# A change to a kernel

A Trainium2 kernel in raw Bass. Each change is traced through the code before it is run; then its result is given, and at the end why.

## The inputs

From the reference program:

~~~python
D_MODEL = 1024
BATCH = 1
SEQ = 512
DEPTH = 2
GRID_W = 64
CTX_LEN = 256
E_CONV = 768
CONV_WIDTH = 31
E_FOURIER = 512
FOURIER_GROUPS = 4
E_REC = 768
REC_HEADS = 6
REC_KEY = E_REC // REC_HEADS
REC_VAL = E_REC // REC_HEADS
CHUNK = 32
N_BRANCH = 3
EPS = 1e-6
K_MAX = 1.0 - 1e-6
_SPLIT_SIZES = (E_CONV, E_CONV, E_CONV,
                E_FOURIER, E_FOURIER,
                E_REC, E_REC, E_REC, E_REC, E_REC,
                N_BRANCH * D_MODEL)
D_IN = 3 * E_CONV + 2 * E_FOURIER + 5 * E_REC + N_BRANCH * D_MODEL
kernel_name = "hybrid_conv_fourier_hgrn2_dit_block"
_drawn_inputs = setup_inputs
def setup_inputs(seed: int = 0) -> dict:
    key = jax.random.key(seed)
    ks = jax.random.split(key, 24)
    def nrm(k, shape, scale):
        return jax.random.normal(k, shape, jnp.float32) * scale
    return {
        "x": nrm(ks[0], (BATCH, SEQ, D_MODEL), 1.0),
        "c": nrm(ks[1], (BATCH, D_MODEL), 1.0),
        "ctx": nrm(ks[2], (BATCH, CTX_LEN, D_MODEL), 1.0),
        "c_ctx": nrm(ks[3], (D_MODEL,), 1.0),
        "w_ada": nrm(ks[4], (DEPTH, D_MODEL, 3 * D_MODEL), 0.5 * D_MODEL ** -0.5),
        "b_ada": nrm(ks[5], (DEPTH, 3 * D_MODEL), 0.02),
        "norm_g": 1.0 + nrm(ks[6], (DEPTH, D_MODEL), 0.02),
        "w_in": nrm(ks[7], (DEPTH, D_MODEL, D_IN), D_MODEL ** -0.5),
        "conv_w": nrm(ks[8], (DEPTH, CONV_WIDTH, 1, E_CONV), CONV_WIDTH ** -0.5),
        "conv_b": nrm(ks[9], (DEPTH, E_CONV), 0.02),
        "conv_ln_g": 1.0 + nrm(ks[10], (DEPTH, E_CONV), 0.02),
        "conv_ln_b": nrm(ks[11], (DEPTH, E_CONV), 0.02),
        "rec_lb": nrm(ks[12], (2, DEPTH, E_REC), 0.5),
        "rec_norm_g": 1.0 + nrm(ks[13], (DEPTH, E_REC), 0.02),
        "w_pa": nrm(ks[14], (DEPTH, E_CONV, D_MODEL), E_CONV ** -0.5),
        "w_pb": nrm(ks[15], (DEPTH, E_FOURIER, D_MODEL), E_FOURIER ** -0.5),
        "w_pc": nrm(ks[16], (DEPTH, E_REC, D_MODEL), E_REC ** -0.5),
        "w_out": nrm(ks[17], (DEPTH, D_MODEL, D_MODEL), D_MODEL ** -0.5),
        "final_g": 1.0 + nrm(ks[18], (D_MODEL,), 0.02),
    }
def setup_inputs(seed=0):
    import zlib
    import numpy as np
    out = dict(_drawn_inputs(seed))
    spreads = {}
    factors = {'ctx': 8.0,
     'c_ctx': 8.0,
     'b_ada': 3.797,
     'norm_g': 7.487,
     'conv_b': 8.0,
     'conv_ln_g': 21.452,
     'conv_ln_b': 23.277,
     'rec_lb': 2.737,
     'rec_norm_g': 8.0,
     'final_g': 8.497}
    for name, (base, spread) in spreads.items():
        noise = np.random.default_rng([zlib.crc32(name.encode()), seed]).standard_normal(out[name].shape)
        drawn = base * np.exp(spread * noise) if base else spread * noise
        out[name] = __import__('jax').numpy.asarray(drawn.astype(out[name].dtype))
    for name, factor in factors.items():
        out[name] = (out[name] * factor).astype(out[name].dtype)
    return out
~~~

## The kernel

This version passes the check below. Parts that the changes do not touch are left out, as marked.

~~~python
from contextlib import ExitStack
import numpy as np
import concourse.bass as bass
from concourse import mybir
P = 128
D_MODEL = 1024
DEPTH = 2
NX = 512
NCTX = 256
T_ALL = NX + NCTX
GRID_W = 64
E_CONV = 768
E_FOURIER = 512
E_REC = 768
# ... lines 15 to 18 left out
KD = D_MODEL // P
JC = E_CONV // P
GF = E_FOURIER // P
HR = E_REC // P
CHUNK = 128
SUB = 32
LEVELS = [0, 1, 2, 4, 8, 16, 32, 64]
NLEV = len(LEVELS)
NMASK = 6
NMIX = 5
# ... lines 29 to 34 left out
VPL = 242
V_NORM, V_BADA, V_CW, V_CB, V_LG, V_LB, V_RG = 0, 8, 32, 218, 224, 230, 236
# ... lines 37 to 39 left out
NVEC = V_CC + 2 * KD
# ... lines 41 to 46 stand in the diff
N_B, N_PB, N_R, N_CZ, N_C, N_PC, N_PA, N_O = 2 * GF, 2 * KD, 4 * HR, HR, 5 * JC, 2 * (KD - JC), 2 * KD, KD
U_B = 0
# ... lines 49 to 52 left out
U_PC = U_C + N_C
U_PA = U_PC + N_PC
U_O = U_PA + N_PA
N_UNITS = U_O + N_O
KB, KC_, KA = E_FOURIER // P, E_REC // P, E_CONV // P
def build(nc, x_in, pos_in, vec_in, const_in, mask_in, dft_in, w_b, w_r, w_cz, w_c, w_g, w_pa, w_pb, w_pc, w_o, w_ada, out):
    ctx = ExitStack()
    with ctx:
        def sb(name, shape, dt=F32):
            return ctx.enter_context(nc.sbuf_tensor(name, shape, dt))
        def sem(name):
            return ctx.enter_context(nc.semaphore(name))
# ... lines 65 to 69 left out
        vec = sb("vec", [P, NVEC])
        const = sb("const", [P, NCONST])
        masks = sb("masks", [P, NMASK, SUB], I32)
        onecol = sb("onecol", [P, 64])
# ... lines 74 to 82 left out
        stc = sb("stc", [P, 192])
# ... lines 84 to 86 left out
        ctx.enter_context(nc.sbuf_tensor("work_area", [P, WORK_KB * 256 + 8], F32))
        def at(name, kb, shape, dt=F32):
            t = nc.alloc_sbuf_tensor_at(name, shape, dt, offset=w0 + int(kb * 1024))
# ... lines 90 to 96 stand in the diff
        x = at("x", 24, [P, KD, T_ALL])
# ... lines 98 to 114 left out
        stq = at("stq", 30, [P, T_ALL])
        stv = at("stv", 33, [P, T_ALL])
        ff = at("ff", 36, [P, 2, T_ALL])
        qq = at("qq", 42, [P, 2, T_ALL])
        kk = at("kk", 48, [P, 2, T_ALL])
        ks = at("ks", 54, [P, T_ALL])
# ... lines 121 to 130 left out
        ot = at("ot", 80, [P, HR, T_ALL])
        km = at("km", 116, [P, 2, T_ALL])
        cz = at("cz", 98, [P, HR, T_ALL])
        ach = at("ach", 24, [P, JC, T_ALL], F32R)
        acl = at("acl", 42, [P, JC, T_ALL], F32R)
        sq_r = at("sq_r", 60, [P, 2, T_ALL])
        t1 = at("t1", 66, [P, 2, T_ALL])
        az = at("az", 60, [P, JC, T_ALL])
# ... lines 139 to 146 left out
        lu = at("lu", 102, [P, 2, T_ALL])
        tm = at("tm", 114, [P, 2, T_ALL])
# ... lines 149 to 157 left out
        aux = ctx.enter_context(nc.psum_tensor("aux", [P, 2048], F32))
        x_keep = nc.dram_tensor("x_keep", [P, KD, T_ALL], F32, kind="Internal").ap()
        raw_full = [sem("raw_full0"), sem("raw_full1")]
        vec_in_s, const_s, mask_s, x_s, pos_s, dft_s = [sem(n) for n in ("vec_loaded", "const_loaded", "masks_loaded", "x_loaded", "pos_loaded", "dft_loaded")]
# ... lines 162 to 164 left out
        unit_mm, unit_out = sem("unit_multiplied"), sem("unit_taken_out")
        setup, c_ready, lb_e, lb_r = sem("setup"), sem("c_sigmoid"), sem("lb_exp"), sem("c_silu_ready")
        x_ready, h_ready = sem("x_ready"), sem("h_ready")
        ada_mm, ada_rowed, ada_tmm, ada_t = sem("ada_rows_multiplied"), sem("ada_rows_out"), sem("ada_columns_multiplied"), sem("ada_ready")
        sq_ready, sq_used = sem("squares_ready"), sem("squares_summed")
        stat_mm, stat_v, stat_s, stat_r = sem("mean_summed"), sem("variance_ready"), sem("root_ready"), sem("scale_ready")
        bc_mm, bc_used = sem("scale_spread"), sem("spread_used")
        ht_ready, hf_ready = sem("normed_ready"), sem("modulated_ready")
        dft_h, dft_ready = sem("dft_rounded"), sem("dft_split")
# ... lines 174 to 182 stand in the diff
        dve_done, act_done = sem("dve_done"), sem("act_done")
        y_out = sem("output_ready")
        def rows(t, off_, *dims, p0=0, n=P):
            width = int(np.prod(t.shape[1:]))
            return bass.AP(t, p0 * width + off_, [[width, n], *[list(d) for d in dims]])
        def wait(e, s, v):
            if not (isinstance(v, int) and v <= 0):
                e.wait_ge(s, v)
# ... lines 191 to 193 left out
            def add(self, ins, s=None, v=None):
                if s is None:
                    self.n += 1
                    s, v = self.s, self.base + self.n
                self.signals.append((s, v))
                return ins.then_inc(s, 1)
            def all_but(self, lag=0):
                s, v = self.signals[-1 - lag]
                assert v is not None
                wait(self.e, s, v)
            def start(self, base):
                self.base, self.n, self.signals = base, 0, [(self.s, base), (self.s, base)]
        def tokens(l):
            return T_ALL if l == 0 else NX
# ... lines 208 to 211 left out
        def half0(l, u):
            return (l * N_UNITS + u) // 2
        class Unit:
            def __init__(self, half, k=0):
                self.half, self.slot = half + k // 2, k % 2
                self.n = self.half * 2 + self.slot
# ... lines 218 to 220 left out
        SQN = [8, 6, 0, 6, 8, 6, 0, 6, 8]
        BCN = [1, 6, 1, 1, 1, 6, 1, 1, 1]
        sq0 = [sum(SQN[:i]) for i in range(10)]
        bc0 = [sum(BCN[:i]) for i in range(10)]
        def fresh(i):
# ... lines 226 to 233 stand in the diff
            def load(u, src, first=False):
                n = src.shape[-1]
                if not first:
                    wait(sp, split, u.n - 1)
                sp.dma_start(raw[:, u.slot, 0:n], src).then_inc(raw_full[u.slot], 16)
# ... lines 239 to 245 stand in the diff
            for l in range(DEPTH):
# ... lines 247 to 277 left out
        def _(pool):
            def split_unit(u, n=1024):
                s = u.slot
                wait(pool, raw_full[s], u.half * 16 + 16)
                wait(pool, unit_mm, u.n - 1)
                pool.sem_inc(passed["pool"], 1)
                nc.gpsimd.tensor_scalar(whi[:, s, 0:n], raw[:, s, 0:n], 1.0, 0.0, ALU.mult, ALU.add).then_inc(rounded, 1)
                wait(pool, rounded, u.n + 1)
                nc.gpsimd.tensor_tensor(wlo[:, s, 0:n], raw[:, s, 0:n], whi[:, s, 0:n].bitcast(F32), ALU.subtract).then_inc(split, 1)
            for l in range(DEPTH):
# ... lines 288 to 299 left out
                with pool.Fori(0, JC // 2) as m:
                    for s in range(2):
                        for k in range(4):
                            split_unit(Unit(half0(l, U_C) + m * 5, 5 * s + k))
                        split_unit(Unit(half0(l, U_C) + m * 5, 5 * s + 4), KC_ * P)
# ... lines 305 to 311 stand in the diff
                    for k in range(2):
                        split_unit(Unit(half0(l, U_O) + d, k))
        @block.tensor
        def _(pe):
            def begin(u):
                wait(pe, split, u.n + 1)
                wait(pe, unit_out, u.n - 1)
            def part(u, t, kcs, nk=KD, rh=hh, rl=hl, ready=None):
                ins = None
                for kc in kcs:
                    if ready is not None:
                        wait(pe, ready[0], ready[1] + kc + 1)
                    for n, (a, b) in enumerate(((whi, rh), (whi, rl), (wlo, rh))):
                        for (c0, c1) in halves(t):
                            ins = nc.tensor.matmul(ps[u.slot][:, c0:c1], a[:, u.slot, kc * P:(kc + 1) * P], b[:, kc, c0:c1],
                                                   start=(kc == 0 and n == 0), stop=(kc == nk - 1 and n == 2))
                if nk - 1 in kcs:
                    ins.then_inc(unit_mm, 1)
            def unit(u, t, nk=KD, rh=hh, rl=hl, ready=None):
                begin(u)
                part(u, t, range(nk), nk, rh, rl, ready)
# ... lines 333 to 350 left out
            def sums(i, tiles, w, src, ready, col_of=lambda k: 0, squares=True):
                wait(pe, bc_used, bc0[i])
                for k in range(tiles):
                    wait(pe, ready[0], ready[1] + k + 1)
                    c = col_of(k)
                    for j in range(4):
                        ins = nc.tensor.matmul(aux[32 * j:32 * j + 32, 0:w], onecol[:, 32 - c:64 - c], src(k)[:, j * w:(j + 1) * w],
                                               start=(k == 0), stop=(k == tiles - 1))
                    if squares:
                        ins.then_inc(sq_used, 1)
                if not squares:
# ... lines 362 to 375 stand in the diff
                wait(pe, bulo, G + 1)
# ... lines 377 to 397 left out
            def recurrence(l, h, us):
# ... lines 399 to 401 left out
                A, B = 0, 1024
# ... lines 403 to 410 stand in the diff
                    elif n == 1:
                        wait(pe, vt_s, H + 1)
                    else:
                        wait(pe, lvl_used, H * (NLEV - 1) + n - 1)
                    for c in range(nch):
# ... lines 416 to 429 left out
                        else:
                            c0 = c * CHUNK
# ... lines 432 to 458 stand in the diff
                        wait(pe, sc_s, H + 1)
# ... lines 460 to 463 left out
                for d, order, o in ((0, FWD, B), (1, BWD, A)):
                    wait(pe, kt_s, 2 * H + 1 + d)
# ... lines 466 to 472 stand in the diff
                    terms = [(vt[:, c, :], sc[:, c, :])]
# ... lines 474 to 481 left out
            def merge(l, hb, nk, rh, rl, ready=None):
                t = tokens(l)
                unit(Unit(hb, 0), t)
                unit(Unit(hb, 1), t, nk, rh, rl, ready)
# ... lines 486 to 497 stand in the diff
                    unit(Unit(half0(l, U_B) + g, 0), t)
# ... lines 499 to 513 left out
                unit(Unit(half0(l, U_CZ), 4), t)
                wait(pe, o_out, (l + 1) * HR)
# ... lines 516 to 531 stand in the diff
                spread_rows(i0 + 2, 0, w, sta, (stat_v, i0 + 3))
                unit(Unit(half0(l, U_PC) + 1, 0), t)
                wait(pe, bc_used, bc0[i0 + 2] + 1)
                sums(i0 + 3, JC, w, lambda k: sq_l[:, k % 2, :], (sq_ready, sq0[i0 + 3]))
# ... lines 536 to 552 stand in the diff
            def take(u, *ops):
# ... lines 554 to 560 left out
            def held():
                act.sem_inc(passed["act"], 1)
            def ada(l, b):
                n = 3 * l + b
                act.wait_ge(ada_mm, n + 1)
                wait(act, ada_tmm, n)
                nc.scalar.activation(ada_row[:, :], aux[:, 1536:2048], ACT.Copy).then_inc(ada_rowed, 1)
            def squares(i, tiles, w4, dst, src, ready=None):
                for k in range(tiles):
                    if ready is not None:
                        wait(act, ready[0], ready[1] + k + 1)
                    wait(act, sq_used, sq0[i] + k - 1)
                    nc.scalar.activation(dst[:, k % 2, 0:w4], src(k), ACT.Square).then_inc(sq_ready, 1)
            def root(i, w):
                act.wait_ge(stat_v, i + 1)
                nc.scalar.activation(stb[:, 0:w], sta[:, 0:w], ACT.Sqrt).then_inc(stat_s, 1)
# ... lines 577 to 585 left out
            act.wait_ge(setup, 2)
# ... lines 587 to 589 left out
            nc.scalar.activation(ctmp[:, :], vec[:, V_CC:V_CC + 2 * KD], ACT.Sigmoid).then_inc(c_ready, 1)
# ... lines 591 to 605 stand in the diff
                    for (i, c0, c1) in segs(T_ALL):
# ... lines 607 to 609 left out
                    nc.scalar.activation(hh[:, k, :], hf[:, k % 2, :], ACT.Copy).then_inc(hf_ready, 1)
# ... lines 611 to 655 left out
                def take_r(h, k):
                    u = Unit(half0(l, U_R) + h * 2, k)
# ... lines 658 to 667 stand in the diff
                        take(u, copy_to(stv[:, :], src[:, 0:T_ALL]))
                def take_vt(h):
                    H = h + l * HR
# ... lines 671 to 686 stand in the diff
                        wait(act, k_tr, 2 * H + d + 1)
                        wait(act, ds_mm, 2 * H)
                        nc.scalar.activation(kt[:, d, :, :].rearrange("p c v -> p (c v)"), aux[:, o:o + 5 * P], ACT.Copy).then_inc(kt_s, 1)
                def take_o(h):
                    H = h + l * HR
                    wait(act, o_mm, H + 1)
                    if not isinstance(h, int):
                        held()
                    nc.scalar.activation(ot[:, h, 0:t], aux[:, 1024:1024 + t], ACT.Copy).then_inc(o_out, 1)
                def take_cz(j):
# ... lines 697 to 730 stand in the diff
                    for s in range(2):
                        def uu(k):
                            return Unit(half0(l, U_C) + m * 5, 5 * s + k)
# ... lines 734 to 740 stand in the diff
                        for k, (dst, f) in ((3, (gst, ACT.Sigmoid)), (4, (pst, ACT.Copy))):
# ... lines 742 to 751 left out
                for k in range(JC + 1):
                    if k < JC:
                        act.wait_ge(lnt_s, l * JC + k + 1)
                        wait(act, tm_s, (2 * l + 1) * HR + k - 1)
                        nc.scalar.activation(lu[:, k % 2, 0:t], cu[:, k, 0:t], ACT.Silu, scale=vec[:, l * VPL + V_LG + k:l * VPL + V_LG + k + 1],
                                             bias=vec[:, l * VPL + V_LB + k:l * VPL + V_LB + k + 1]).then_inc(lu_s, 1)
                    if k > 0:
# ... lines 759 to 765 stand in the diff
                act.dma_start(x[:, :, :], x_keep).then_inc(x_back, 16)
                for k in range(KD):
                    act.wait_ge(p_done, s16 + 8)
                    nc.scalar.activation(hh[:, k, 0:t], y[:, k, 0:t], ACT.Copy).then_inc(hf_ready, 1)
# ... lines 770 to 775 left out
                def take_o_unit(hb, k, dv):
                    u = Unit(hb, k)
                    wait(act, unit_mm, u.n + 1)
                    wait(act, x_ready, KD * (l + 1) + dv - 1)
                    if not isinstance(dv, int):
                        held()
# ... lines 782 to 793 stand in the diff
                act.dma_start(out[:, k, :], outb[:, k, :]).then_inc(out_s, 16)
            act.wait_ge(out_s, 16 * KD)
        @block.vector
        def _(dve):
            own = Done(dve, dve_done)
            add = own.add
            tt, ts, stt = nc.vector.tensor_tensor, nc.vector.tensor_scalar, nc.vector.scalar_tensor_tensor
            def loop(a, b, per, body):
                base = own.base + own.n
                with dve.Fori(a, b) as i:
                    own.start((i - a) * per + base if per else base)
                    body(i)
                    assert own.n == per, own.n
                own.start(base + (b - a) * per)
# ... lines 808 to 865 left out
            for l in range(DEPTH):
                add(ts(oml[:, l, :, :], l2(7 - l), -1.0, 1.0, ALU.mult, ALU.add))
# ... lines 868 to 881 stand in the diff
# ... lines 882 to 922 left out
# ... lines 923 to 939 stand in the diff
                        wait(dve, lvl_mm, H * NLEV + n + 1)
                        if m < 32:
# ... lines 942 to 948 stand in the diff
# ... lines 949 to 967 left out
                    def widen(n):
                        m = LEVELS[n]
                        nb = T_ALL // m
# ... lines 971 to 983 stand in the diff
                        for d, order, o in ((0, FWD, 1024), (1, BWD, 0)):
# ... lines 985 to 987 left out
                            else:
# ... lines 989 to 991 left out
                                if n < 4:
# ... lines 993 to 1016 stand in the diff
                    for s in range(2):
                        j = m * 2 + s
                        hb = half0(l, U_C) + m * 5
                        wait(dve, unit_out, Unit(hb, 5 * s + 1).n + 1)
# ... lines 1021 to 1054 left out
                dve.wait_ge(bc_mm, bc0[i0 + 3] + 1)
                for k in range(JC):
                    v = quarters(cu[:, k, 0:t], w)
                    add(tt(v, v, spread(w), ALU.mult), lnt_s, l * JC + k + 1)
# ... lines 1059 to 1074 stand in the diff
                    dve.wait_ge(hf_ready, (2 * l + 1) * KD + k + 1)
# ... lines 1076 to 1079 left out
                def residual(d):
                    for k in range(2):
# ... lines 1082 to 1088 stand in the diff
            w = NX // 4
# ... lines 1090 to 1094 left out
def _channel_major(a):
    return a.T.reshape(-1, P, a.shape[0]).transpose(1, 0, 2)
def _columns(v):
    return v.reshape(-1, P).T
def _positions():
    rows_, quarter = NX // GRID_W, D_MODEL // 4
    omega = (1.0 / (np.float32(10000.0) ** (np.arange(quarter, dtype=np.float32) / np.float32(quarter)))).astype(np.float32)
    er = np.arange(rows_, dtype=np.float32)[:, None] * omega
# ... lines 1103 to 1111 stand in the diff
        a = 2 * np.pi * (np.outer(np.arange(n), np.arange(n)) % n) / n
# ... lines 1113 to 1117 left out
def _small_constants():
# ... lines 1119 to 1123 left out
    const = np.concatenate([p == c, *sel, (p % 32) == sub, asel], 1).astype(np.float32)
# ... lines 1125 to 1129 left out
def kernel(x, c, ctx, c_ctx, w_ada, b_ada, norm_g, w_in, conv_w, conv_b, conv_ln_g, conv_ln_b,
# ... lines 1131 to 1137 left out
    L = range(DEPTH)
    a_val, a_gate, a_z, b_u, b_z, q, f_f, f_b, i_, c_z, gates = np.cumsum([0, *[E_CONV] * 3, *[E_FOURIER] * 2, *[E_REC] * 5])
    const, masks = _small_constants()
# ... lines 1141 to 1143 left out
    vec = np.concatenate([v for layer in per_layer for v in layer] + [_columns(rec_lb[d, l]) for d in range(2) for l in L]
                         + [_columns(final_g), np.stack([_columns(c[0]), _columns(c_ctx)], 2).reshape(P, 2 * KD)], 1)
# ... lines 1146 to 1172 left out
~~~

## The check

Each version is built for the chip and then run in the instruction-level simulator with its race detector on. The run must end, and the outputs must be finite and agree with the reference within bounds. A version can fail by a data race, a semaphore race, a deadlock, NaN or inf, wrong values, a read of memory that it has not written, or a refusal by the build. The simulator fills memory that was never written with NaN and refuses most reads of bytes that still belong to an earlier tile. The race detector takes semaphore waits and drains, with what follows from them, as order. Queue order serves between TensorE's matmuls and transposes, except in the row-tile case below; on another engine it does not order a compute instruction's write after an earlier compute instruction's read, whatever the distance. It also counts as data races, when nothing orders them, two engines on one PSUM bank and 32-partition quadrant, reads included; two matmuls from different row tiles of one tiling mode into one bank and quadrant; and two Pool instructions in which different Q7 cores both read or both write the same 16 partitions, the cores being counted from each operand's start partition. A wait on an engine's compute instruction covers its earlier compute instructions. Most reads of SBUF or PSUM bytes last written under another tensor's name are refused, padding included.

## Change 1, to the kernel above

~~~diff
--- before.py
+++ after.py
@@ -41,6 +41,7 @@
 D_XC, D_XS = 0, 4 * NX
 D_CC, D_CS = 8 * NX, 8 * NX + 2 * NCTX
 D_CH = 8 * NX + 4 * NCTX
+NPOS = KD // 2 * (NX // GRID_W + GRID_W)
 NDFT = D_CH + 2 * P
 K_ID, K_SEL, K_MSK, K_ASEL = 0, P, 7 * P, 7 * P + SUB
 NCONST = 7 * P + SUB + 4
@@ -90,7 +91,7 @@
             assert int(kb * 1024) + int(np.prod(shape[1:])) * 4 <= WORK_KB * 1024, name
             return t
         y = at("y", 0, [P, KD, T_ALL])
-        pos = at("pos", 0, [P, KD, NX])
+        pos = at("pos", 0, [P, NPOS])
         sq_h = at("sq_h", 16, [P, 2, T_ALL])
         dft_raw = at("dft_raw", 0, [P, NDFT])
         bt = at("bt", 21, [P, T_ALL])
@@ -174,9 +175,9 @@
         bulo, dft1_mm, a_out, alo_s = sem("bu_split"), sem("dft1_done"), sem("dft1_out"), sem("dft1_split")
         dft2_mm, abt, abh_s, abl_s = sem("dft2_done"), sem("fourier_gated"), sem("fourier_rounded"), sem("fourier_split")
         p_done, y_ready = sem("merge_done"), sem("y_split")
-        v_tr, vt_s, lvl_mm, lvl_ready, lvl_used = sem("v_transposed"), sem("v_rows_ready"), sem("level_multiplied"), sem("level_ready"), sem("level_taken_out")
+        v_tr, vt_s, lvl_mm, k_ready, q_ready, lvl_used = sem("v_transposed"), sem("v_rows_ready"), sem("level_multiplied"), sem("level_k_ready"), sem("level_q_ready"), sem("level_taken_out")
         k_tr, kt_s, ds_mm, s_ready, o_mm, o_out, sc_s, km_s = sem("k_transposed"), sem("k_rows_ready"), sem("state_terms_ready"), sem("states_ready"), sem("o_multiplied"), sem("o_out"), sem("scores_ready"), sem("k_mixed")
-        tm_s, ac_h, ac_l = sem("operand_ready"), sem("operand_rounded"), sem("operand_split")
+        tm_s, ac_h, ac_l, ca_l = sem("operand_ready"), sem("operand_rounded"), sem("rec_operand_split"), sem("conv_operand_split")
         u_done, conv_done = sem("conv_input_ready"), sem("conv_done")
         xc_s, lnt_s, lu_s = sem("centred"), sem("ln_scaled"), sem("ln_silu_ready")
         passed = {n: sem(f"{n}_passed") for n in ("act", "dve", "pool")}
@@ -226,8 +227,8 @@
             return sum(1 for k in range(i) if k not in (2, 6))
         def quarters(ap2, w):
             return ap2.rearrange("p (j w) -> p j w", w=w)
-        def spread(w):
-            return aux[:, :].rearrange("p (b c) -> p b c", b=4)[:, :, 0:w]
+        def spread(w, r=0):
+            return aux[:, :].rearrange("p (b c) -> p b c", b=4)[:, :, 256 * (r % 2):256 * (r % 2) + w]
         block = ctx.enter_context(nc.Block())
         @block.sync
         def _(sp):
@@ -239,7 +240,7 @@
             sp.dma_start(vec[:, :], vec_in).then_inc(vec_in_s, 16)
             sp.dma_start(const[:, :], const_in).then_inc(const_s, 16)
             sp.dma_start(x[:, :, :], x_in).then_inc(x_s, 16)
-            sp.dma_start(pos[:, :, :], pos_in).then_inc(pos_s, 16)
+            sp.dma_start(pos[:, :], pos_in).then_inc(pos_s, 16)
             sp.dma_start(ada_w[0][:, :, :, :], w_ada[0, 0]).then_inc(ada_full[0], 16)
             sp.dma_start(ada_w[1][:, :, :, :], w_ada[0, 1]).then_inc(ada_full[1], 16)
             sp.dma_start(masks[:, :, :], mask_in).then_inc(mask_s, 16)
@@ -305,7 +306,13 @@
                 with pool.Fori(0, KD - JC) as d:
                     split_unit(Unit(half0(l, U_PC) + d, 0))
                     split_unit(Unit(half0(l, U_PC) + d, 1), KC_ * P)
-                with pool.Fori(0, KD) as d:
+                split_unit(Unit(half0(l, U_PA), 0))
+                split_unit(Unit(half0(l, U_PA), 1), KA * P)
+                for k in range(JC):
+                    pool.wait_ge(ac_h, (2 * l + 1) * HR + k + 1)
+                    t = tokens(l)
+                    nc.gpsimd.tensor_tensor(acl[:, k, 0:t], tm[:, k % 2, 0:t], ach[:, k, 0:t].bitcast(F32), ALU.subtract).then_inc(ca_l, 1)
+                with pool.Fori(1, KD) as d:
                     split_unit(Unit(half0(l, U_PA) + d, 0))
                     split_unit(Unit(half0(l, U_PA) + d, 1), KA * P)
                 with pool.Fori(0, KD // 2) as d:
@@ -362,14 +369,22 @@
                     ins.then_inc(stat_mm, 1)
             def spread_rows(i, r, w, src, ready):
                 wait(pe, ready[0], ready[1])
-                wait(pe, bc_used, bc0[i] + r)
+                wait(pe, bc_used, bc0[i] + max(r - 1, 0))
                 for j in range(4):
-                    ins = nc.tensor.matmul(aux[:, 512 * j:512 * j + w], const[32 * j:32 * j + 32, K_SEL + r * P:K_SEL + (r + 1) * P],
+                    ins = nc.tensor.matmul(aux[:, 512 * j + 256 * (r % 2):512 * j + 256 * (r % 2) + w], const[32 * j:32 * j + 32, K_SEL + r * P:K_SEL + (r + 1) * P],
                                            src[32 * j:32 * j + 32, 0:w], start=True, stop=True)
                 ins.then_inc(bc_mm, 1)
-            def h_stats(i, w):
-                sums(i, KD, w, lambda k: sq_h[:, k % 2, :], (sq_ready, sq0[i]))
-                spread_rows(i, 0, w, stc, (stat_r, fresh(i) + 1))
+            def x_sums(i, w, first, n=2, stop=False):
+                wait(pe, sq_ready, first + sq0[i] + n)
+                for k in range(n):
+                    for j in range(4):
+                        ins = nc.tensor.matmul(aux[32 * j:32 * j + 32, 0:w], onecol[:, 32:64], sq_h[:, k % 2, j * w:(j + 1) * w],
+                                               start=False, stop=stop and k == n - 1)
+                    ins.then_inc(sq_used, 1)
+            def clear_sums(i, w):
+                wait(pe, bc_used, bc0[i])
+                for j in range(4):
+                    nc.tensor.matmul(aux[32 * j:32 * j + 32, 0:w], onecol[:, 0:32], const[:, 0:w], start=True, stop=False)
             def dft1(l, g):
                 G = l * GF + g
                 wait(pe, unit_out, Unit(half0(l, U_B) + g, 0).n + 1)
@@ -403,8 +418,11 @@
                 def level(n):
                     m = LEVELS[n]
                     o = B if n % 2 == 0 else A
-                    wait(pe, lvl_ready, H * NLEV + max(n, 1))
-                    if 0 < m < 32:
+                    if n > 0:
+                        wait(pe, q_ready, H * NLEV + n)
+                    if n == 0 or m >= 32:
+                        wait(pe, k_ready, H * NLEV + max(n, 1))
+                    else:
                         wait(pe, km_s, H * NMIX + n)
                     if n == 0:
                         wait(pe, o_out, H)
@@ -432,27 +450,28 @@
                             nc.tensor.matmul(aux[0:64, o + c * 64:o + (c + 1) * 64], kk[:, 0, c0:c0 + 64], qq[:, 0, c0 + 64:c0 + 128], start=True, stop=True)
                             ins = nc.tensor.matmul(aux[64:128, o + c * 64:o + (c + 1) * 64], kk[:, 1, c0 + 64:c0 + 128], qq[:, 1, c0:c0 + 64], start=True, stop=True)
                     ins.then_inc(lvl_mm, 1)
-                todo = [(u, tt, kc) for (u, tt) in us[1:] for kc in range(KD)]
+                todo = [(u, tt, kc) for (u, tt) in us for kc in range(KD)]
                 def fill(n):
                     for _ in range(min(n, len(todo))):
                         u, tt, kc = todo.pop(0)
                         if kc == 0:
                             begin(u)
                         part(u, tt, [kc])
-                unit(us[0][0], us[0][1])
+                fill(3)
                 wait(pe, unit_out, us[0][0].n)
                 wait(pe, s_ready, 2 * H)
                 for c in range(6):
                     ins = nc.tensor.transpose(aux[:, A + c * P:A + (c + 1) * P], stv[:, c * P:(c + 1) * P], ident)
                 ins.then_inc(v_tr, 1)
                 level(0)
+                fill(1)
                 level(1)
                 for n in range(2, NLEV):
-                    fill(2)
+                    fill(3)
                     level(n)
                 fill(3)
                 for d, order, o in ((0, FWD, B), (1, BWD, A)):
-                    wait(pe, lvl_ready, (H + 1) * NLEV)
+                    wait(pe, k_ready, (H + 1) * NLEV)
                     if d == 0:
                         wait(pe, lvl_used, (H + 1) * (NLEV - 1))
                     else:
@@ -466,7 +485,7 @@
                     for n, c in enumerate(order):
                         ins = nc.tensor.matmul(aux[:, o + n * P:o + (n + 1) * P], kt[:, d, n, :], vt[:, c, :], start=True, stop=True)
                     ins.then_inc(ds_mm, 1)
-                fill(5)
+                fill(3)
                 wait(pe, s_ready, 2 * H + 2)
                 wait(pe, sc_s, H + 1)
                 for c in range(nch):
@@ -486,12 +505,19 @@
             for l in range(DEPTH):
                 t = tokens(l)
                 i0 = 4 * l
-                ada(l, 0)
-                ada(l, 1)
+                if l == 0:
+                    pe.wait_ge(setup, 1)
+                    sums(0, KD, T_ALL // 4, lambda k: sq_h[:, k % 2, :], (sq_ready, 0))
+                    ada(0, 0)
+                    ada(0, 1)
                 wait(pe, ada_t, 3 * l + 2)
-                h_stats(i0, T_ALL // 4)
-                unit(Unit(half0(l, U_B), 0), t, ready=(h_ready, l * KD))
-                unit(Unit(half0(l, U_B), 1), t)
+                spread_rows(i0, 0, T_ALL // 4, stc, (stat_r, fresh(i0) + 1))
+                first = [Unit(half0(l, U_B), k) for k in range(2)]
+                for u in first:
+                    begin(u)
+                for kc in range(KD):
+                    for u in first:
+                        part(u, t, [kc], ready=(h_ready, l * KD))
                 wait(pe, bc_used, bc0[i0] + 1)
                 dft1(l, 0)
                 with pe.Fori(1, GF) as g:
@@ -516,16 +542,15 @@
                 sums(i0 + 1, HR, w, lambda k: sq_r[:, k % 2, :], (sq_ready, sq0[i0 + 1]), col_of=lambda k: k)
                 u5 = Unit(half0(l, U_CZ), 5)
                 begin(u5)
-                part(u5, t, range(0, 4))
+                part(u5, t, range(0, KD - HR))
                 for r in range(HR):
                     spread_rows(i0 + 1, r, w, stc, (stat_r, fresh(i0 + 1) + 1))
-                    if r < 4:
-                        part(u5, t, [4 + r])
+                    part(u5, t, [KD - HR + r])
                 with pe.Fori(0, JC // 2) as m:
                     for s in range(2):
                         for k in range(4):
                             unit(Unit(half0(l, U_C) + m * 5, 5 * s + k), t)
-                        pe.wait_ge(ac_l, (2 * l + 1) * HR)
+                        pe.wait_ge(ac_l, (l + 1) * HR)
                         unit(Unit(half0(l, U_C) + m * 5, 5 * s + 4), t, KC_, ach, acl)
                 merge(l, half0(l, U_PC), KC_, ach, acl)
                 sums(i0 + 2, JC, w, lambda k: cu[:, k, :], (conv_done, l * JC), squares=False)
@@ -536,17 +561,31 @@
                 unit(Unit(half0(l, U_PC) + 1, 1), t, KC_, ach, acl)
                 spread_rows(i0 + 3, 0, w, stc, (stat_r, fresh(i0 + 3) + 1))
                 unit(Unit(half0(l, U_PA), 0), t)
-                unit(Unit(half0(l, U_PA), 1), t, KA, ach, acl, ready=(ac_l, (2 * l + 1) * HR))
+                unit(Unit(half0(l, U_PA), 1), t, KA, ach, acl, ready=(ca_l, l * JC))
                 with pe.Fori(1, KD) as d:
                     merge(l, half0(l, U_PA) + d, KA, ach, acl)
                 wait(pe, bc_used, bc0[i0 + 4])
                 ada(l, 2)
+                i, w = i0 + 4, t // 4
                 unit(Unit(half0(l, U_O), 0), t, ready=(y_ready, l * KD))
                 unit(Unit(half0(l, U_O), 1), t)
-                with pe.Fori(1, KD // 2) as d:
+                clear_sums(i, w)
+                with pe.Fori(1, KD // 2 - 1) as d:
                     for k in range(2):
                         unit(Unit(half0(l, U_O) + d, k), t)
-            h_stats(8, NX // 4)
+                    x_sums(i, w, (d - 1) * 2)
+                if l == 0:
+                    ada(1, 0)
+                    ada(1, 1)
+                for k in range(2):
+                    unit(Unit(half0(l, U_O) + KD // 2 - 1, k), t)
+                x_sums(i, w, KD - 4)
+                x_sums(i, w, KD - 2, n=1)
+                wait(pe, sq_ready, sq0[i] + KD)
+                for j in range(4):
+                    ins = nc.tensor.matmul(aux[32 * j:32 * j + 32, 0:w], onecol[:, 32:64], sq_h[:, 1, j * w:(j + 1) * w], start=False, stop=True)
+                ins.then_inc(sq_used, 1)
+            spread_rows(8, 0, NX // 4, stc, (stat_r, fresh(8) + 1))
         @block.scalar
         def _(act):
             own = Done(act, act_done)
@@ -591,15 +630,17 @@
             for l in range(DEPTH):
                 t = tokens(l)
                 i0 = 4 * l
-                for b in range(2):
-                    ada(l, b)
+                if l == 0:
+                    squares(0, KD, T_ALL, sq_h, lambda k: x[:, k, :], ready=(x_ready, 0))
+                root(i0, 192)
+                if l == 0:
+                    for b in range(2):
+                        ada(0, b)
+                act.wait_ge(sq_used, sq0[i0 + 1])
+                act.wait_ge(ada_t, 3 * l + 2)
+                act.dma_start(dft_raw[:, :], dft_in).then_inc(dft_s, 16)
                 act.wait_ge(x_ready, (l + 1) * KD)
                 act.dma_start(x_keep, x[:, :, :]).then_inc(x_kept, 16)
-                squares(i0, KD, T_ALL, sq_h, lambda k: x[:, k, :])
-                root(i0, 192)
-                act.wait_ge(sq_used, sq0[i0 + 1])
-                act.dma_start(dft_raw[:, :], dft_in).then_inc(dft_s, 16)
-                act.wait_ge(ada_t, 3 * l + 2)
                 for k in range(KD):
                     act.wait_ge(ht_ready, l * KD + k + 1)
                     wait(act, h_ready, l * KD + k - 1)
@@ -658,10 +699,10 @@
                     src = ps[u.slot]
                     H = h + l * HR
                     if k < 2:
-                        wait(act, lvl_ready, H * NLEV - (NLEV - 1))
+                        wait(act, k_ready, H * NLEV - (NLEV - 1))
                         take(u, copy_to(sig[:, k, :], src[:, 0:T_ALL], ACT.Sigmoid, scale=-1.0))
                     elif k == 2:
-                        wait(act, lvl_mm, H * NLEV - (NLEV - 1))
+                        wait(act, lvl_mm, H * NLEV - (NLEV - 2))
                         take(u, copy_to(stq[:, 0:t], src[:, 0:t]))
                     else:
                         wait(act, v_tr, H)
@@ -671,16 +712,15 @@
                     wait(act, v_tr, H + 1)
                     wait(act, o_mm, H)
                     nc.scalar.activation(vt[:, :, :].rearrange("p c v -> p (c v)"), aux[:, 0:T_ALL], ACT.Copy).then_inc(vt_s, 1)
-                def mix(h):
+                def mix(h, n):
                     H = h + l * HR
-                    for n in range(1, NMIX + 1):
-                        m = LEVELS[n]
-                        wait(act, lvl_ready, H * NLEV + n)
-                        if n > 2:
-                            wait(act, lvl_mm, H * NLEV + n - 1)
-                        else:
-                            wait(act, o_mm, H)
-                        nc.scalar.activation(km[:, n % 2, 0:t], rows(kk, 0, [2 * m, t // (2 * m)], [T_ALL + m, 2], [1, m]), ACT.Copy).then_inc(km_s, 1)
+                    m = LEVELS[n]
+                    wait(act, k_ready, H * NLEV + n)
+                    if n > 2:
+                        wait(act, lvl_mm, H * NLEV + n - 1)
+                    else:
+                        wait(act, o_mm, H)
+                    nc.scalar.activation(km[:, n % 2, 0:t], rows(kk, 0, [2 * m, t // (2 * m)], [T_ALL + m, 2], [1, m]), ACT.Copy).then_inc(km_s, 1)
                 def take_kt(h):
                     H = h + l * HR
                     for d, o in ((0, 1024), (1, 0)):
@@ -697,34 +737,30 @@
                     u = Unit(half0(l, U_CZ), j)
                     take(u, copy_to(cz[:, j, 0:t], ps[u.slot][:, 0:t], ACT.Silu))
                 if l == 1:
-                    act.wait_ge(ac_l, 2 * HR)
+                    act.wait_ge(ca_l, JC)
                 for k in range(4):
                     take_r(0, k)
+                def recurrence(h, take_):
+                    take_vt(h)
+                    for n in range(1, 4):
+                        mix(h, n)
+                    take_(0)
+                    for n in range(4, NMIX + 1):
+                        mix(h, n)
+                    take_(1)
+                    take_(2)
+                    take_kt(h)
+                    take_o(h)
+                    take_(3)
                 with act.Fori(1, HR) as h:
-                    take_r(h, 0)
-                    take_vt(h - 1)
-                    mix(h - 1)
-                    take_r(h, 1)
-                    take_kt(h - 1)
-                    take_r(h, 2)
-                    take_o(h - 1)
-                    take_r(h, 3)
-                take_cz(0)
-                take_vt(HR - 1)
-                mix(HR - 1)
-                take_cz(1)
-                take_kt(HR - 1)
-                take_cz(2)
-                take_o(HR - 1)
-                own.all_but()
-                take_cz(3)
+                    recurrence(h - 1, lambda k: take_r(h, k))
+                recurrence(HR - 1, take_cz)
                 act.wait_ge(o_out, (l + 1) * HR)
                 squares(i0 + 1, HR, t, sq_r, lambda k: ot[:, k, 0:t])
                 take_cz(4)
                 root(i0 + 1, t // 4)
+                take_cz(5)
                 for k in range(HR):
-                    if k == 4:
-                        take_cz(5)
                     operand(2 * l * HR, k, t, ach)
                 s8 = 24 * l + 8
                 with act.Fori(0, JC // 2) as m:
@@ -734,7 +770,7 @@
                         for k, (dst, f) in enumerate(((sg, ACT.Sigmoid), (av, ACT.Copy))):
                             wait(act, u_done, m * 2 + (s + l * JC))
                             take(uu(k), copy_to(dst[:, 0:t], ps[uu(k).slot][:, 0:t], f))
-                        act.wait_ge(ac_l, (2 * l + 1) * HR)
+                        act.wait_ge(ac_l, (l + 1) * HR)
                         act.wait_ge(unit_mm, uu(2).n + 1)
                         held()
                         nc.scalar.activation(az[:, m * 2 + s, 0:t], ps[uu(2).slot][:, 0:t], ACT.Silu).then_inc(unit_out, 1)
@@ -759,7 +795,7 @@
                         operand((2 * l + 1) * HR, k - 1, t, ach)
                 s16 = 24 * l + 16
                 merge(l, half0(l, U_PA), s16, gst, pst)
-                act.wait_ge(ac_l, (2 * l + 2) * HR)
+                act.wait_ge(ca_l, (l + 1) * JC)
                 act.dma_start(ada_w[2][:, :, :, :], w_ada[l, 2]).then_inc(ada_full[2], 16)
                 with act.Fori(1, KD) as d:
                     merge(l, half0(l, U_PA) + d, d + s16, gst, pst)
@@ -782,12 +818,27 @@
                     for (i, c0, c1) in segs(t):
                         ins = nc.scalar.activation(oxs[:, k, c0:c1], ps[u.slot][:, c0:c1], ACT.Copy, scale=adat[:, 16 + dv, i:i + 1])
                     ins.then_inc(unit_out, 1)
+                def square(k, dv):
+                    wait(act, x_ready, KD * (l + 1) + dv + 1)
+                    wait(act, sq_used, sq0[i0 + 4] + dv - 1)
+                    if not isinstance(dv, int):
+                        held()
+                    nc.scalar.activation(sq_h[:, k, 0:t], x[:, dv, 0:t], ACT.Square).then_inc(sq_ready, 1)
                 for k in range(2):
                     take_o_unit(half0(l, U_O), k, k)
-                with act.Fori(1, KD // 2) as d:
+                act.wait_ge(y_ready, (l + 1) * KD)
+                with act.Fori(1, KD // 2 - 1) as d:
                     for k in range(2):
                         take_o_unit(half0(l, U_O) + d, k, d * 2 + k)
-            squares(8, KD, NX, sq_h, lambda k: x[:, k, 0:NX], ready=(x_ready, 2 * KD))
+                        square(k, d * 2 + (k - 2))
+                if l == 0:
+                    for b in range(2):
+                        ada(1, b)
+                for k in range(2):
+                    take_o_unit(half0(l, U_O) + KD // 2 - 1, k, KD - 2 + k)
+                    square(k, KD - 4 + k)
+                for k in range(2):
+                    square(k, KD - 2 + k)
             root(8, NX // 4)
             for k in range(KD):
                 act.wait_ge(y_out, k + 1)
@@ -868,14 +919,18 @@
             dve.wait_ge(x_s, 16)
             dve.wait_ge(pos_s, 16)
             for k in range(KD):
-                add(tt(x[:, k, 0:NX], x[:, k, 0:NX], pos[:, k, :], ALU.add), x_ready)
+                nr = NX // GRID_W
+                p_ap = rows(pos, k * nr, [1, nr], [0, GRID_W]) if k < KD // 2 else rows(pos, KD // 2 * nr + (k - KD // 2) * GRID_W, [0, nr], [1, GRID_W])
+                xk = x[:, k, 0:NX].rearrange("p (r c) -> p r c", c=GRID_W)
+                add(tt(xk, xk, p_ap, ALU.add), x_ready)
             for l in range(DEPTH):
                 t = tokens(l)
                 i0 = 4 * l
                 w = t // 4
-                for b in range(2):
-                    ada(l, b)
                 variance(i0, 192, D_MODEL, EPS)
+                if l == 0:
+                    for b in range(2):
+                        ada(0, b)
                 dve.wait_ge(bc_mm, bc0[i0] + 1)
                 for k in range(KD + 1):
                     if k < KD:
@@ -923,17 +978,17 @@
                 def head(h, hb_v):
                     H = h + l * HR
                     nch = chunks(l)
-                    wait(dve, unit_out, hb_v * 2 - 1)
-                    wait(dve, o_mm, H)
-                    own.all_but()
+                    wait(dve, unit_out, hb_v * 2 - 2)
                     for d in range(2):
                         add(ts(kk[:, d, :], sig[:, d, :], oml[:, l, d, bass.ds(h, 1)] if not isinstance(h, int) else oml[:, l, d, h:h + 1],
                                K_MAX, ALU.mult, ALU.min))
                     own.all_but()
                     add(ts(ff[:, :, :], kk[:, :, :], -1.0, 1.0, ALU.mult, ALU.add))
-                    add(tt(ks[:, 0:t], kk[:, 0, 0:t], kk[:, 1, 0:t], ALU.add))
+                    add(tt(ks[:, 0:t], kk[:, 0, 0:t], kk[:, 1, 0:t], ALU.add), k_ready, H * NLEV + 1)
+                    wait(dve, unit_out, hb_v * 2 - 1)
+                    wait(dve, o_mm, H)
                     own.all_but(1)
-                    add(tt(qq[:, :, 0:t], rows(stq, 0, [0, 2], [1, t]), ff[:, :, 0:t], ALU.mult), lvl_ready, H * NLEV + 1)
+                    add(tt(qq[:, :, 0:t], rows(stq, 0, [0, 2], [1, t]), ff[:, :, 0:t], ALU.mult), q_ready, H * NLEV + 1)
                     def place(n):
                         m = LEVELS[n]
                         o = 1024 if n % 2 == 0 else 0
@@ -942,7 +997,8 @@
                             src = aux[:, o:o + nch * SUB].rearrange("p (c t) -> p c t", t=SUB)
                             dst = near[:, 0:nch * SUB].rearrange("p (c t) -> p c t", t=SUB)
                             msk = rows(masks, n * SUB, [0, nch], [1, SUB])
-                            own.all_but()
+                            if n > 0:
+                                wait(dve, lvl_used, H * (NLEV - 1) + n)
                             if m == 0:
                                 add(tt(dst, src, rows(const, K_MSK, [0, nch], [1, SUB]), ALU.mult), lvl_used, H * (NLEV - 1) + n + 1)
                             else:
@@ -971,13 +1027,13 @@
                         src = tl[m]
                         q_ap = rows(qq, m, [T_ALL - m, 2], [2 * m, t // (2 * m)], [1, m])
                         k_ap = rows(kk, 0, [T_ALL + m, 2], [2 * m, nb // 2], [1, m])
+                        add(tt(k_ap, k_ap, rows(src, 1, [nb - 1, 2], [2, nb // 2], [0, m]), ALU.mult), k_ready, H * NLEV + n + 1)
+                        add(tt(q_ap, q_ap, rows(src, 0, [nb + 1, 2], [2, t // (2 * m)], [0, m]), ALU.mult), q_ready, H * NLEV + n + 1)
                         add(tt(tl[2 * m][:, :, :], rows(src, 0, [nb, 2], [2, nb // 2]), rows(src, 1, [nb, 2], [2, nb // 2]), ALU.mult))
-                        add(tt(q_ap, q_ap, rows(src, 0, [nb + 1, 2], [2, t // (2 * m)], [0, m]), ALU.mult))
-                        add(tt(k_ap, k_ap, rows(src, 1, [nb - 1, 2], [2, nb // 2], [0, m]), ALU.mult), lvl_ready, H * NLEV + n + 1)
                     place(0)
                     for n in range(1, NLEV):
                         wait(dve, lvl_mm, H * NLEV + n + 1)
-                        own.all_but()
+                        own.all_but(1)
                         widen(n)
                         place(n)
                     for n in range(5):
@@ -993,24 +1049,25 @@
                                     add(ins)
                                 else:
                                     add(ins, s_ready, 2 * H + 1 + d)
-                NHEAD = 4 + 2 * (NLEV - 1) + 4 + 2 * 4
+                NHEAD = 3 + (NLEV - 1) + 4 + 2 * 4
                 loop(0, HR, NHEAD, lambda h: head(h, h * 2 + (half0(l, U_R) + 2)))
                 variance(i0 + 1, w, P, EPS)
+                for k in range(HR):
+                    dve.wait_ge(bc_mm, bc0[i0 + 1] + k + 1)
+                    v = quarters(ot[:, k, 0:t], w)
+                    add(tt(v, v, spread(w, k), ALU.mult), bc_used, bc0[i0 + 1] + k + 1)
                 for k in range(HR + 1):
-                    n = 2 * l * HR + k
                     if k < HR:
-                        dve.wait_ge(bc_mm, bc0[i0 + 1] + k + 1)
-                        wait(dve, ac_h, n - 1)
-                        wait(dve, ac_l, n - 1)
-                        add(tt(quarters(t1[:, k % 2, 0:t], w), quarters(ot[:, k, 0:t], w), spread(w), ALU.mult), bc_used, bc0[i0 + 1] + k + 1)
                         dve.wait_ge(unit_out, Unit(half0(l, U_CZ), k).n + 1)
-                        own.all_but()
-                        add(stt(t1[:, k % 2, 0:t], t1[:, k % 2, 0:t], vec[:, l * VPL + V_RG + k:l * VPL + V_RG + k + 1], cz[:, k, 0:t], ALU.mult, ALU.mult), tm_s)
+                        wait(dve, bc_used, bc0[i0 + 1] + k + 1)
+                        wait(dve, ac_h, 2 * l * HR + k - 1)
+                        wait(dve, ac_l, l * HR + k - 1)
+                        add(stt(t1[:, k % 2, 0:t], ot[:, k, 0:t], vec[:, l * VPL + V_RG + k:l * VPL + V_RG + k + 1], cz[:, k, 0:t], ALU.mult, ALU.mult), tm_s)
                     if k > 0:
-                        dve.wait_ge(ac_h, n)
+                        dve.wait_ge(ac_h, 2 * l * HR + k)
                         add(tt(acl[:, k - 1, 0:t], t1[:, (k - 1) % 2, 0:t], ach[:, k - 1, 0:t].bitcast(F32), ALU.subtract), ac_l)
                 W = t + 2 * PAD if l == 0 else t
-                dve.wait_ge(ac_l, (2 * l + 1) * HR)
+                dve.wait_ge(ac_l, (l + 1) * HR)
                 add(nc.vector.memset(ub[:, :], 0.0))
                 own.all_but()
                 def conv(m):
@@ -1059,16 +1116,11 @@
                 own.all_but()
                 dve.sem_inc(bc_used, 1)
                 merge(l, half0(l, U_PC) + 1, JC + 1, s8 + JC + 1, gst, pst)
-                for k in range(JC + 1):
-                    n = (2 * l + 1) * HR + k
-                    if k < JC:
-                        dve.wait_ge(lu_s, l * JC + k + 1)
-                        wait(dve, ac_h, n - 1)
-                        wait(dve, ac_l, n - 1)
-                        add(tt(tm[:, k % 2, 0:t], lu[:, k % 2, 0:t], az[:, k, 0:t], ALU.mult), tm_s)
-                    if k > 0:
-                        dve.wait_ge(ac_h, n)
-                        add(tt(acl[:, k - 1, 0:t], tm[:, (k - 1) % 2, 0:t], ach[:, k - 1, 0:t].bitcast(F32), ALU.subtract), ac_l)
+                for k in range(JC):
+                    dve.wait_ge(lu_s, l * JC + k + 1)
+                    wait(dve, ac_h, (2 * l + 1) * HR + k - 1)
+                    wait(dve, ca_l, l * JC + k - 1)
+                    add(tt(tm[:, k % 2, 0:t], lu[:, k % 2, 0:t], az[:, k, 0:t], ALU.mult), tm_s)
                 s16 = 24 * l + 16
                 loop(0, KD, 1, lambda d: merge(l, half0(l, U_PA) + d, d, d + s16, gst, pst))
                 for k in range(KD):
@@ -1082,7 +1134,11 @@
                         wait(dve, unit_out, Unit(half0(l, U_O) + d, k).n + 1)
                         xd = x[:, d * 2 + k, 0:t]
                         add(tt(xd, xd, oxs[:, k, 0:t], ALU.add), x_ready)
-                loop(0, KD // 2, 0, residual)
+                loop(0, KD // 2 - 1, 0, residual)
+                if l == 0:
+                    for b in range(2):
+                        ada(1, b)
+                residual(KD // 2 - 1)
             variance(8, NX // 4, D_MODEL, EPS)
             dve.wait_ge(bc_mm, bc0[8] + 1)
             own.all_but()
@@ -1103,9 +1159,7 @@
     ec = np.arange(GRID_W, dtype=np.float32)[:, None] * omega
     er = np.concatenate([np.sin(er), np.cos(er)], -1)
     ec = np.concatenate([np.sin(ec), np.cos(ec)], -1)
-    full = np.concatenate([np.broadcast_to(er[:, None], (rows_, GRID_W, D_MODEL // 2)),
-                           np.broadcast_to(ec[None], (rows_, GRID_W, D_MODEL // 2))], -1)
-    return _channel_major(full.reshape(NX, D_MODEL)).astype(np.float32)
+    return np.concatenate([_channel_major(e).reshape(P, -1) for e in (er, ec)], 1).astype(np.float32)
 def _fourier_matrices():
     parts = []
     for n in (NX, NCTX):
~~~

### Trace

1. Hunks in order.
 - NPOS and `pos` become [P, 288] at offset 0, with `_positions` and the DVE position add rewritten for it.
 - `lvl_ready` is split into `k_ready` and `q_ready`. `ca_l` is added for the conv operand split, so `ac_l` now counts HR per layer.
 - `spread(w, r)` and `spread_rows` place row r at column 256*(r%2) of each aux bank. The `bc_used` wait is relaxed to `max(r - 1, 0)`.
 - Pool takes over the conv `acl` subtraction, between the U_PA unit 0 splits and `Fori(1, KD)`.
 - `h_stats` is replaced by `x_sums` and `clear_sums`, accumulating in aux bank 0 during the U_O units. `ada(1, 0)` and `ada(1, 1)` move into the end of layer 0.
 - PE interleaves the first two U_B units, and `fill` is rebalanced in the recurrence.
 - ACT reorders `squares`, `root`, `ada` and the dft DMA, splits `mix(h, n)`, and adds `square`.
 - DVE reorders `head` and `widen`, changes NHEAD, scales `ot` in place, drops its conv `acl` work, and takes the last residual out of the loop.

2. Position table. KD//2 = 4, nr = 8, so the row part is 4*8 = 32 columns and the column part 4*64 = 256, total 288 = NPOS. For k = 0 the operand is [1, 8], [0, 64] from 0. For k = 7 it starts at 32 + 3*64 = 224 and runs to 287. The host concatenates `er` (8 rows per channel tile) and `ec` (64) in that order. The bytes are written by the DMA under the name `pos` before `pos_s` reaches 16. This closes.

3. Pool's conv split. Do t1/tm or `acl` get overwritten early? Pool waits `ac_h >= (2l+1)*HR + k + 1`; ACT raised that after the DVE write of `tm`. DVE reuses `tm[:, k % 2]` only after `wait(dve, ca_l, l * JC + k - 1)` and the matching `ac_h`, so the reader of k-2 has finished on both engines. The old reader of `acl` is the last U_PC unit on PE; DVE writes `tm` only after `merge(l, half0(l, U_PC) + 1, ...)`. The body of that merge is left out. Pool splits both PA unit 0 halves before the loop, so PE's `ready=(ca_l, l * JC)` can be met: at l = 1, k = 0 it asks for 7, and the count is then 6 plus 1. There is no cycle. The operands are SBUF, of the same kinds as in `split_unit`.

4. Sums over the O units. `Fori(1, 3)` gives d = 1, 2, so `x_sums` asks for sq0+2 and sq0+4; the tail asks for +6, +7, +8. ACT squares dv = 0..3 in the loop, then 4, 5, 6, 7, in slots dv%2. `sq_used` rises 2+2+2+1+1 = 8 = SQN[4]. `square` dv waits `sq_used >= sq0 + dv - 1`, which covers the reader of dv-2. `sq_h` (16 to 22 KB) overlaps `y` tiles 5 to 7, but ACT first waits `y_ready >= (l + 1) * KD`, so `y` has been consumed. `clear_sums` multiplies by `onecol[:, 0:32]`, the complement of the column window used for c = 0; its contents are in a left-out line.

5. The moved `ada(1, b)`. PE issues it after the d = 2 sums, ACT after the takes of d = 2, and DVE after residuals 0 to 2, so the orders agree. The reload of `ada_w` and the bank of the transposed columns are left out, so neither a missing load nor a clash with the open accumulation in bank 0 can be shown.

6. DVE counts. In `head`, unnamed adds are now two `ts` plus `ff` = 3, with `ks` and `qq` signalling by name. `widen` keeps one unnamed add, the `tl` product, over 7 levels. NHEAD = 3 + 7 + 4 + 8 agrees. `own.all_but(1)` before `qq` selects `ff`, and the `ff` wait also covers the earlier `ts`. Before `widen(1)` it selects `q_ready`, which covers the `kk` and `qq` inputs. Before `widen(2)` it selects the `tl` product of level 1. These close as far as printed.

7. Level semaphores. `level(n)` waits `q_ready >= H*NLEV + n` and either `k_ready` or `km_s`. `widen(n)` signals n+1 only after `lvl_mm >= H*NLEV + n + 1`, so level n reads operands before their next rescale. `mix(h, n)` waits `k_ready >= H*NLEV + n`. Nothing is short by one here.

8. Spread rows for the recurrence norm, index i = i0 + 1 with BCN = 6. The question is whether PE and DVE stay apart in the PSUM banks. PE runs `spread_rows(i0 + 1, r, ...)` for r = 0..5, separated only by `part(u5, t, [KD - HR + r])`.
 - r = 0 waits `bc_used >= bc0[i]` and writes `aux[:, 512*j : 512*j + w]` for j = 0..3. The stationary operand has P columns, so all 128 partitions are written. `bc_mm` becomes bc0+1.
 - DVE then passes `dve.wait_ge(bc_mm, bc0[i0 + 1] + k + 1)` with k = 0 and reads `spread(w, 0)`, columns 0:w of each group of 512, raising `bc_used` to bc0+1 on completion.
 - r = 1 waits `bc_used >= bc0[i] + max(0, 0)` = bc0[i], already met. It writes columns 256:256+w of the same four groups.

9. Are the two halves in different banks? A group of 512 fp32 is 2 KiB, one bank. With w = 192 in layer 0, row 0 occupies 0:192 and row 1 occupies 256:448 of the same bank, on the same four quadrants. The halves separate the bytes, not the banks. The Trainium skill's page on PSUM says that TensorE writing and VectorE reading one bank and quadrant collide even at disjoint columns, and that guarding must be by bank × quadrant.

10. Does anything else order them? The r = 1 matmul's other wait is `stat_r`, the same value as for r = 0. The intervening `part(u5, ...)` has no `ready` argument and `begin(u5)` ran earlier, so it waits on nothing from DVE. Thus DVE's row 0 read and PE's row 1 write have no edge in either direction. The middle trip is alike: r = 3 waits bc0+2, meaning rows 0 and 1 used, while DVE may be reading row 2 in the same banks. At r = 5 the wait is bc0+4, which leaves the row 4 read open. The former `bc0[i] + r` supplied exactly the missing edge.

11. Remaining places. DVE's in-place scaling of `ot` follows `stat_r`, hence the squares were read. The later `stt` waits `bc_used >= bc0 + k + 1` for its own write. `take_cz(5)` needs u5, whose parts PE finishes after the six rows; the first DVE loop does not wait for it, so there is no deadlock. `dft_raw` (0 to 21 KB) is loaded after `sq_used >= sq0[i0 + 1]`, which closes its overlap with `sq_h`. The single-row spreads use r = 0 and keep their old waits.

12. Weighing. Counts and operands close, save where lines are left out (the `ada_w` reload, the merge body). One fault stands on printed lines and is unordered on every schedule: from layer 0 on, row r+1's matmuls write the four aux banks while VectorE may read row r from them. It is met in the first layer, before the moved `ada` or the new sums. The forecast is a PSUM bank conflict reported as a data race.

Verdict before the run: it fails with a data race (chance of passing: 5 in 100).

### Result

The version failed with a data race.

~~~text
PsumBankConflict: PSUM bank conflict (core 0): DVE READ(aux) and the earlier PE WRITE(aux) both use PSUM bank 4, partitions 0-31, and nothing orders them: the earlier instruction is PE instruction #4023 and engine DVE is only synchronized with PE instructions through #4016.
Prior Instruction I-3458 :  PE Matmult wait:S[spread_used]>=1 out=[dt.float32@aux_set+256:[[2048, 128], [1, 192]]] in=[dt.float32@stc_set:[[192, 32], [1, 192]], dt.float32@const_set+256:[[932, 32], [1, 128]]] start_tensor_calc=True stop_tensor_calc=True tile_size=(32, 128) tile_position=(0, 0) 
Current Instruction I-8851 : DVE TensorTensor wait:S[scale_spread]>=2 out=[dt.float32@ot_91_set:[[4608, 128], [1, 768]]] in=[dt.float32@ot_91_set:[[4608, 128], [1, 768]], dt.float32@aux_set:[[2048, 128], [512, 4], [1, 192]]] op=AluOpType.mult  update:S[spread_used]++1
~~~

## Trying a fix

Steps 8 to 10 found this. PE's matmul into `aux_set+256` is row 1, passing on `spread_used` >= 1, which is bc0[1]; DVE's read at offset 0 is row 0, awaiting `scale_spread` >= 2. Bank 4 is shared. The wait needs every earlier row used: `bc0[i] + r`.

~~~diff
--- before.py
+++ after.py
@@ -370,5 +370,5 @@
             def spread_rows(i, r, w, src, ready):
                 wait(pe, ready[0], ready[1])
-                wait(pe, bc_used, bc0[i] + max(r - 1, 0))
+                wait(pe, bc_used, bc0[i] + r)
                 for j in range(4):
                     ins = nc.tensor.matmul(aux[:, 512 * j + 256 * (r % 2):512 * j + 256 * (r % 2) + w], const[32 * j:32 * j + 32, K_SEL + r * P:K_SEL + (r + 1) * P],
~~~

Row r now waits for DVE to finish rows 0 to r - 1, so no spread matmul meets a read of an earlier row. DVE's first scaling loop needs only the rows, not `take_cz(5)`, so no cycle arises, and single-row spreads keep their waits. No count or space changes. The main risk is a hidden fault: the left-out `ada` body may use bank 0 beside the open sums, or the reordered heads may race later. Chance of passing: 66 in 100.

The patched version passed the check.

The pass confirms that the restored wait is enough in the simulator; the patched version was not run on a chip. It cures the fault and adds no more order than the shared banks need. It gives up the overlap of writing row r + 1 while DVE reads row r, so the offset `256 * (r % 2)` stays but no longer serves a purpose. The forecast's risk in the left-out `ada` body was a guess, and no failure came of it.

## Why change 1 failed

Two engines must be kept apart per PSUM bank and 32-partition quadrant, whatever the columns; the rule comes from the check's text and the Trainium skill's PSUM page. Before the change, `bc0[i] + r` made each row wait for DVE's own increment after it had read the row before.

A chip would be harmed if the accesses overlap: the PSUM page measured TensorE writes against VectorE reads, disjoint columns included, raising `PSUM_COLLISION`, with wrong data read. Not run on a chip.

The trace in hindsight. The forecast of a data race was right, and steps 8 to 10 decided it. Step 7 is too broad at n = 0: under `if n > 0:` `level(0)` waits on `k_ready` and not on `q_ready`. Steps 3, 4 and 5 left the merge body, the contents of `onecol`, the `ada_w` reload and the bank of the transposed columns open, and step 6 holds only as far as printed. The patched version differs from the failing one only in the wait, so in the simulator these doubts caused no failure; on a chip they are not run.

To carry over. When a PSUM buffer is split in two so that one engine can use one half while another engine uses the other, as TensorE writes and VectorE reads here, check that the halves lie in different banks or quadrants before relaxing the wait, since disjoint columns of one bank still collide.
